# A change to a kernel

A Trainium2 kernel in raw Bass. Each change is traced through the code before it is run; then its result is given, and at the end why.

## The inputs

From the reference program:

~~~python
D_MODEL = 1024
BATCH = 1
SEQ = 256
DEPTH = 1
HG_HEADS = 4
HG_KDIM = 128
HG_VDIM = 128
HG_F = HG_HEADS * HG_KDIM
HG_V = HG_HEADS * HG_VDIM
HG_CHUNK = 64
MLA_HEADS = 8
MLA_NOPE = 64
MLA_ROPE = 32
MLA_VDIM = 64
MLA_QK = MLA_NOPE + MLA_ROPE
MLA_Q_RANK = 256
MLA_KV_RANK = 128
ATTN_BLOCK = 128
ROPE_THETA = 10000.0
N_GROUPS = 8
EXPERTS_PER_GROUP = 8
N_EXPERTS = N_GROUPS * EXPERTS_PER_GROUP
TOP_K = 2
D_EXPERT = 256
MOE_BLOCK = 128
PLE_DIM = 256
EPS = 1e-6
IN_WIDTHS = (HG_F, HG_F, HG_F, HG_V, HG_V, MLA_Q_RANK, MLA_KV_RANK, MLA_ROPE, D_MODEL, D_MODEL)
D_IN = HG_F * 3 + HG_V * 2 + MLA_Q_RANK + MLA_KV_RANK + MLA_ROPE + 2 * D_MODEL
GRID_W = 64
CTX_LEN = 256
CONV_W = 1024
CONV_K = 3
N_HEADS = 16
HEAD_DIM = 64
ATTN_W = N_HEADS * HEAD_DIM
WIN_ROWS_MAX = 8
WIN_COLS = 16
ROPE_BASE = 10000.0
N_BRANCH = 2
IN_SIZES = [CONV_W] * 4 + [ATTN_W] * 4 + [D_MODEL] * N_BRANCH
IN_COLS = sum(IN_SIZES)
K_OFF = 4 * CONV_W + ATTN_W
V_END = 4 * CONV_W + 3 * ATTN_W
def setup_inputs(seed=0):
    out = dict(first_inputs(seed))
    for name, value in second_inputs(seed + 1).items():
        if name != "x":
            out[name + "_2"] = value
    return out
def setup_inputs(seed=0):
    import zlib
    import numpy as np
    out = dict(_drawn_inputs(seed))
    spreads = {}
    factors = {'mla_qa_norm': 3.095,
     'mla_kva_norm': 3.132,
     'q_norm': 4.651,
     'k_norm': 4.314,
     'b_rg': 13.382,
     'b_re': 24.449,
     'conv_b_2': 8.0,
     'rpb_2': 31.596,
     'hg_lb': 3.985,
     'ln_ple': 4.85,
     'b_mod_2': 3.412,
     'post_g_2': 3.894}
    for name, (base, spread) in spreads.items():
        noise = np.random.default_rng([zlib.crc32(name.encode()), seed]).standard_normal(out[name].shape)
        drawn = base * np.exp(spread * noise) if base else spread * noise
        out[name] = __import__('jax').numpy.asarray(drawn.astype(out[name].dtype))
    for name, factor in factors.items():
        out[name] = (out[name] * factor).astype(out[name].dtype)
    return out
~~~

## The kernel

This version passes the check below. Parts that the changes do not touch are left out, as marked.

~~~python
from contextlib import ExitStack
import numpy as np
import concourse.bass as bass
from concourse import mybir
F32 = mybir.dt.float32
I32 = mybir.dt.int32
U8 = mybir.dt.uint8
ALU = mybir.AluOpType
ACT = mybir.ActivationFunctionType
AX_X = mybir.AxisListType.X
P = 128
T = 256
TT = T // P
D = 1024
DK = D // P
# ... lines 16 to 18 left out
MH, NOPE, ROPE, VD = 8, 64, 32, 64
QK = NOPE + ROPE
QR, KVR = 256, 128
NG, EPG = 8, 8
FE = 256
SLOT = 64
# ... lines 25 to 34 left out
VEC_ROWS, _at = {}, 0
for _name, _n in (("pre_g_2", 8), ("b_mod_2", 16), ("conv_w_2", 24), ("conv_b_2", 8), ("c_2", 8), ("c_ctx_2", 8),
                  ("ln_mix", 8), ("ln_ple", 8), ("mla_qa_norm", 2), ("mla_kva_norm", 1), ("hg_lb", 16)):
    VEC_ROWS[_name] = (_at, _n)
    _at += _n
NVEC = _at
# ... lines 41 to 46 left out
def constants():
# ... lines 48 to 62 left out
    half = HD // 2
# ... lines 64 to 67 left out
    ang = where * inv.astype(np.float32)[d % 16][:, None]
    put("cosT", np.cos(ang.astype(np.float64)))
    put("sinT", np.sin(ang.astype(np.float64)))
    qc = i % GW
    start = np.clip(qc - WIN // 2, 0, GW - WIN)
    kc = np.arange(T) % GW
    inside = (kc[None, :] >= start[:, None]) & (kc[None, :] < start[:, None] + WIN)
    put("winmask", np.where(inside, 0.0, -1e30))
    put("invfreq", 10000.0 ** (-np.arange(16, dtype=np.float32) / np.float32(16)))
    put("iota_slot", np.arange(P) % SLOT)
    put("rev8", 8 - np.arange(8))
    put("pick2", i[:, None] % 32 == np.arange(2)[None, :])
    put("row0", (i % 32 == 0)[:, None])
    put("round_id", np.arange(ROUNDS))
    m = np.zeros((P, 6, P), np.float32)
# ... lines 83 to 90 left out
def build(nc, a, out):
    with ExitStack() as ctx:
        sems = {}
        def S(name):
            if name not in sems:
                sems[name] = ctx.enter_context(nc.semaphore(name))
            return sems[name]
        def sb(name, shape, dt=F32):
            return ctx.enter_context(nc.sbuf_tensor(name, shape, dt))
        ring = sb("ring", [P, RING, 2048])
        X = sb("X", [P, TT, D])
        HN = sb("HN", [P, TT, D])
# ... lines 103 to 109 stand in the diff
        RB = sb("RB", [P, 72])
        RW = sb("RW", [P, DK, 72])
        LNM = sb("LNM", [P, DK])
        PG = sb("PG", [P, D])
        POSI = sb("POSI", [P, TT], I32)
        SM = sb("SM", [P, 1200])
        RT = sb("RT", [P, 16], I32)
        sm_at = [0]
        def small(*shape):
            n = int(np.prod(shape))
# ... lines 120 to 126 left out
        AR = sb("AR", [P, 25152])
        def area(at, *shape):
            n = int(np.prod(shape))
            assert at + n <= 25152, (at, shape)
            v = AR[:, at:at + n]
            if len(shape) == 2:
                v = v.rearrange("p (a b) -> p a b", a=shape[0])
            if len(shape) == 3:
                v = v.rearrange("p (a b c) -> p a b c", a=shape[0], b=shape[1])
            if len(shape) == 4:
                v = v.rearrange("p (a b c d) -> p a b c d", a=shape[0], b=shape[1], c=shape[2])
            return v
        def const(name):
            at, n = CONST_COLS[name]
            return CST[:, at:at + n]
        def vec(name, k=0, n=1):
            at = VEC_ROWS[name][0] + k
            return VEC[:, at:at + n]
        def over(ap, *shape):
            return ap.to_broadcast([P] + list(shape))
        ident = const("ident")
# ... lines 148 to 155 left out
        M0 = 12288
        CQ = area(M0, TT, QR)
        CK = area(M0 + 512, TT, 160)
        CQT = area(M0 + 832, 2, T)
        CKT = area(M0 + 1344, T)
        KV = area(M0 + 1600, TT, D)
        QKM = area(M0 + 3648, 2, TT, MH * QK)
        QKT = area(M0 + 6720, MH, 512)
        SQ = area(M0 + 6720, 2, TT * MH, QK)
        PR = area(M0 + 10816, 2, TT, T)
        PT = area(M0 + 11840, 2, TT, T)
        FC = area(M0, GH, T)
        BX = area(1024, GH, T)
        DEC = [(area(M0 + 3648, GH * T), area(M0 + 4672, GH * T)), (area(2048, GH * T), area(M0 + 5696, GH * T))]
# ... lines 170 to 175 stand in the diff
        KC = area(1024, DK, T)
        VC = area(M0 + 10816, TT, D)
        PP = area(3072, TT, D)
        PRAW = area(5120, TT, T)
        PTR = area(5632, 2, T)
        CSQ = area(M0 + 6720, TT, D)
        BGT = area(M0 + 10816, D)
        MRW = area(M0 + 11840, 2, 256)
        E0 = 6144
# ... lines 185 to 206 left out
        V2 = area(E0 + 14352, TT, D)
# ... lines 208 to 216 left out
        MODT = small(16, 2)
        CC = small(DK, 32)
        CSG = small(DK, 2)
        ACOL = small(2, DK)
# ... lines 221 to 223 left out
        ss = {n: small(2) for n in ("x", "hm", "ctx", "ple", "two", "y")}
        rs = {n: small(2) for n in ss}
# ... lines 226 to 243 left out
        B = [ctx.enter_context(nc.psum_tensor(f"bank{i}", [P, 512], F32)) for i in range(8)]
# ... lines 245 to 249 left out
        def fill(src, name, feature=True, ncols=256):
# ... lines 251 to 299 left out
        of = {}
# ... lines 301 to 314 left out
        def wait_result(eng, i):
            n, v = ready_sem(i)
            eng.wait_ge(S(n), v)
        bank_no = [2 + n % 2 if r[0] == "gate" else 1 if r[0] == "yconv" else n % 4 for n, r in enumerate(results)]
        def bank_of(i):
            return B[bank_no[i]]
# ... lines 321 to 332 left out
        beside = area(M0 - 2048, MRING - RING + 2, 2048)
# ... lines 334 to 351 left out
            slot_after.append(slot_sum[_s])
        missing = {moe_slot(j): 16 for j in EXTRA}
        CTX_AT = {(0, 3): 0, (1, 1): 1, (1, 3): 2, (2, 1): 3, (2, 3): 4}
        def ctx_slot(n):
            return extra_slot[n % 2].rearrange("p (k n) -> p k n", k=DK)
        def c_slot(f):
            return (C_BASE + f - NA) % RING
        def slot_of(f):
            return f % RING if f < NA else c_slot(f)
# ... lines 361 to 383 stand in the diff
                dst = expert_slot(j, extra)
                arrived = S("arr_extra") if extra else S(f"arr_m{moe_slot(j)}")
                if kind == "down":
                    src = a["w2"][0, bass.ds(g * EPG + e, 1), :, :].rearrange("o (c p) n -> p (o c) n", p=P)
                    sp.dma_start(dst.rearrange("p (c n) -> p c n", c=2), src).then_inc(arrived, 16)
                else:
                    name = ("w1", "w3")[half]
                    src = a[name][0, bass.ds(g * EPG + e, 1), :, :].rearrange("o (p k) n -> p (o k) n", p=P)
                    sp.dma_start(dst.rearrange("p (k n) -> p k n", k=DK), src).then_inc(arrived, 16)
            for j in (4, 5, 0, 1, 2, 3, 12, 13, 14, 6, 7, 8, 9, 10, 11):
                if j in EXTRA or j < MRING - RING:
                    sp.wait_ge(S("merged"), 4)
                else:
                    sp.wait_ge(S("res_a"), last_result[NA - MRING + j] + 1)
                expert_dma(j, 0, extra=j in EXTRA)
            for j in range(MRING + len(EXTRA), NM):
                sp.wait_ge(S("moe_used"), j - MRING + 1)
                expert_dma(j, 0)
            def context_dma(n):
                if n < 2:
                    sp.wait_ge(S("moe_used"), EXTRA[n] + 1)
                else:
                    sp.wait_ge(S("ctx_ps"), n - 1)
                sp.dma_start(ctx_slot(n), CTX[n][0][0]).then_inc(S(f"arr_ctx{n % 2}"), 16)
            sp.wait_ge(S("table"), 1)
            ctx_behind = {(1, 1): 0, (1, 6): 1, (1, 14): 2, (2, 4): 3, (2, 14): 4}
            for r in (1, 2):
                g = sp.value_load(RT[0:1, r + 1:r + 2], min_val=0, max_val=NG - 1)
                for j in range(NM):
                    sp.wait_ge(S("moe_used"), r * NM + j - MRING + 1)
# ... lines 414 to 416 left out
            rounds = sp.value_load(RT[0:1, 0:1], min_val=4, max_val=ROUNDS)
            with sp.Fori(2, rounds - 1) as r:
                g = sp.value_load(RT[0:1, bass.ds(r + 2, 1)], min_val=0, max_val=NG - 1)
                for j in range(NM):
                    sp.wait_ge(S("moe_used"), r * NM + (NM + j - MRING + 1))
                    expert_dma(j, g)
            used = sp.value_load(RT[0:1, 14:15], min_val=4 * NM - RING, max_val=ROUNDS * NM)
            for f in range(NA, NA + NC_):
                if f - NA < RING:
                    sp.wait_ge(S("moe_used"), used + (f - NA + 1))
                else:
                    sp.wait_ge(S("res_c"), last_result[f - RING] - NRA + 1)
                sp.dma_start(slot_view(f), fills[f][0]).then_inc(S(f"arr_a{slot_of(f)}"), 16)
            for t in range(TT):
                for half in range(2):
                    sp.wait_ge(S("final"), 2 * t + half + 1)
                    c = slice(512 * half, 512 * half + 512)
                    sp.dma_start(out[0, t * P:t * P + P, c], HN[:, t, c]).then_inc(S("stored"), 16)
            sp.wait_ge(S("stored"), 16 * TT * 2)
        def wait_slot(pe, f):
            pe.wait_ge(S(f"arr_a{slot_of(f)}"), 16 * sum(slot_of(g) == slot_of(f) for g in range(f + 1)))
        @block.tensor
        def _(pe):
            def wait_bank(i):
# ... lines 441 to 447 stand in the diff
                if c0 == 0 and 0 in parts:
                    wait_slot(pe, f)
                w, bank = slot_view(f), bank_of(i)
# ... lines 451 to 456 stand in the diff
                        else:
                            mm = pe.matmul(bank[:, part * 256:part * 256 + n], act[:, k, part * P:part * P + P],
                                           w[:, k, c0:c0 + n], start=(k == 0), stop=(k == k_n - 1))
                if 1 in parts:
                    mm.then_inc(S(ready_sem(i)[0]), 1)
            def products(name, act):
                for i in of[name]:
                    product(i, act)
            def turn_rows(src, first_bank=4):
                for k in range(DK):
                    for t in range(TT):
                        mm = pe.transpose(B[first_bank + k // 2][:, (k % 2) * T + t * P:(k % 2) * T + t * P + P], src(k, t), ident)
                    if k % 2 == 1:
# ... lines 470 to 485 stand in the diff
                    pe.transpose(B[4][:, c * T + t * P:c * T + t * P + P], CQ[:, t, c * P:c * P + P], ident)
            for t in range(TT):
                mm = pe.transpose(B[5][:, t * P:t * P + P], CK[:, t, 0:P], ident)
            mm.then_inc(S("lat_ps"), 1)
            pe.wait_ge(S("latT"), 1)
            products("uq", CQT)
            products("ukv", CKT.unsqueeze(1))
            pe.wait_ge(S("silu_c"), 1)
            def modulation(i):
# ... lines 495 to 497 left out
                for k in range(DK):
                    g = k % 4
                    mm = pe.matmul(bank_of(i)[32 * g:32 * g + 32, 0:256], CC[:, k, :], w[:, k, :],
                                   start=(k < 4), stop=(k >= 4))
                mm.then_inc(S("res_a"), 1)
            def modulation_sum(u):
                pe.wait_ge(S("emptied_act"), emptied[of["mod"][u]][1])
                row = MRW[:, u % 2, :]
                if u < 8:
                    for part in range(2):
                        mm = pe.matmul(B[7][:, 4 * u + 2 * part:4 * u + 2 * part + 2], row[:, part * P:part * P + P],
                                       const("pick2"), start=True, stop=True)
                else:
                    mm = pe.matmul(B[5 + (u - 8) // 2][:, (u % 2) * 256:(u % 2) * 256 + 256], const("row0"), row,
# ... lines 512 to 514 left out
            for i in range(of["q"][0], of["gate"][0]):
                if results[i][0] == "mod":
                    modulation(i)
                else:
                    product(i, HT)
                if pending is not None:
# ... lines 521 to 524 left out
            def gate_product(n=1):
                for _ in range(n):
                    i, part = gate_halves.pop(0)
                    product(i, HT, parts=(part,))
            pe.wait_ge(S("mod_in"), 1)
            pe.wait_ge(S("normed"), nth("qk", NORMED))
# ... lines 531 to 597 left out
            def turn_context(j, bank):
                if j == 0:
                    pe.wait_ge(S("normed"), nth("ctx", NORMED))
# ... lines 601 to 605 left out
                mm.then_inc(S("turned"), 1)
# ... lines 607 to 624 left out
            pe.wait_ge(S("normed"), nth("o", NORMED))
# ... lines 626 to 636 left out
            pe.wait_ge(S("emptied_dve"), emptied[of["out"][-1]][1])
# ... lines 638 to 642 left out
            pe.wait_ge(S("small_in"), SMALL)
# ... lines 644 to 682 left out
            def moe_round(r, first=False):
# ... lines 684 to 758 left out
                for t in range(TT):
                    for half in range(2):
                        rows = slice(half * SLOT, half * SLOT + SLOT)
# ... lines 762 to 766 left out
            pe.wait_ge(S("normed"), nth("hm", NORMED))
# ... lines 768 to 784 left out
            pe.wait_ge(S("normed"), nth("two", NORMED))
# ... lines 786 to 827 left out
            conv_out = [(i, part) for i in of["yconv"] for part in range(2)]
            scores2(0)
            for u in range(H2):
                if u + 1 < H2:
                    scores2(u + 1)
                if u % 2 == 0:
                    i, part = conv_out[u // 2]
                    product(i, YA, parts=(part,))
                elif u >= 3:
                    values2(u // 2 - 1)
                for n in (2 * u, 2 * u + 1):
# ... lines 839 to 841 left out
                    for kt in range(4):
                        mm = pe.transpose(B[6 + n % 2][:, kt * P:kt * P + P], PR2[:, n % 4, kt * P:kt * P + P], ident)
# ... lines 844 to 846 left out
            products("yattn", HT)
            pe.wait_ge(S("merged2"), 4)
            for t in range(TT):
                for n, i in enumerate(of["wo"]):
                    _, f, _, _, _ = results[i]
                    if t == 0:
                        wait_slot(pe, f)
                    for k in range(DK):
                        mm = pe.matmul(B[4 * t + n][:, 0:256], GA[:, k, t * P:t * P + P], slot_view(f)[:, k, :],
                                       start=(k == 0), stop=(k == DK - 1))
# ... lines 857 to 865 stand in the diff
                    if k % 2 == 0:
# ... lines 867 to 891 stand in the diff
            act.dma_start(POSI[:], a["positions"].rearrange("o (t p) -> p (o t)", p=P),
                          allow_slow_non_contiguous=True).then_inc(S("small_in"), 16)
            act.dma_start(MSF, a["masks"].rearrange("p a b -> p (a b)"))\
               .then_inc(S("masks_in"), 16)
            act.dma_start(RB[:, 0:8], a["b_rg"][0].partition_broadcast(P)).then_inc(S("small_in"), 16)
            act.dma_start(RB[:, 8:72], a["b_re"][0].partition_broadcast(P)).then_inc(S("small_in"), 16)
            act.dma_start(RW[:, :, 0:8], a["w_rg"][0].rearrange("(p k) n -> p k n", p=P)).then_inc(S("small_in"), 16)
            act.dma_start(RW[:, :, 8:72], a["w_re"][0].rearrange("(p k) n -> p k n", p=P)).then_inc(S("small_in"), 16)
            act.dma_start(LNM[:], a["ln_moe"][0].rearrange("(p k) -> p k", p=P)).then_inc(S("small_in"), 16)
            act.dma_start(PG[:], a["post_g_2"][0].partition_broadcast(P)).then_inc(S("small_in"), 16)
            act.dma_start(BGT[:], a["b_mod_2"][0, 2048:3072].partition_broadcast(P)).then_inc(S("small_in"), 16)
            act.dma_start(HN[:], a["ctx_2"][0].rearrange("(t p) d -> p t d", p=P)).then_inc(S("ctx_in"), 16)
            act.wait_ge(S("cc"), 1)
            nc.scalar.activation(CSG, CC[:, :, 0:2], ACT.Sigmoid).then_inc(S("sig_c"), 1)
            act.wait_ge(S("emptied_dve"), emptied[of["ckv"][0]][1])
            for t in range(TT):
                nc.scalar.activation(CQT[:, t, :], CQ[:, t, :], ACT.Square, accum_out=SSL[:, t:t + 1])
            for t in range(TT):
                ins = nc.scalar.activation(CKT[:, t * P:t * P + P], CK[:, t, 0:P], ACT.Square, accum_out=SSL[:, 2 + t:3 + t])
            ins.then_inc(S("sumsq"), 1)
# ... lines 912 to 914 left out
            for n, i in enumerate(of["f"]):
                wait_result(act, i)
                nc.scalar.activation(SF[:, 2 * n:2 * n + 2, :].rearrange("p a t -> p (a t)"), bank_of(i)[:, :],
                                     ACT.Sigmoid).then_inc(S("emptied_act"), 1)
            act.wait_ge(S("ctx_in"), 16)
            for t in range(TT):
                ins = nc.scalar.activation(CSQ[:, t, :], HN[:, t, :], ACT.Square, accum_out=ss["ctx"][:, t:t + 1])
            ins.then_inc(S("sumsq"), 1)
            for n, i in enumerate(of["ukv"]):
                wait_result(act, i)
                nc.scalar.activation(KV[:, :, 256 * n:256 * n + 256], bank_of(i)[:, :].rearrange("p (t c) -> p t c", t=TT),
                                     ACT.Copy).then_inc(S("emptied_act"), 1)
# ... lines 927 to 929 left out
            for i in range(of["q"][0], of["gate"][0]):
# ... lines 931 to 936 left out
                elif name == "v":
                    nc.scalar.activation(V[:, :, 256 * n:256 * n + 256], bank_of(i)[:, :].rearrange("p (t c) -> p t c", t=TT),
                                         ACT.Copy).then_inc(S("emptied_act"), 1)
# ... lines 940 to 942 left out
                else:
                    if n >= 2:
                        act.wait_ge(S("mod_sum"), n - 1)
                    nc.scalar.activation(MRW[:, n % 2, :], bank_of(i)[:, 0:256], ACT.Copy).then_inc(S("emptied_act"), 1)
                if i == of["mod"][3]:
                    act.wait_ge(S("sumsq"), nth("ctx"))
                    act.wait_ge(S("emptied_dve"), emptied[of["uq"][-1]][1])
                    nc.scalar.activation(SQ[:, 0], QKM[:, 0].rearrange("p t (h d) -> p (t h) d", h=MH), ACT.Square)
                    act.wait_ge(S("km"), 1)
                    nc.scalar.activation(SQ[:, 1], QKM[:, 1].rearrange("p t (h d) -> p (t h) d", h=MH), ACT.Square)\
                      .then_inc(S("sumsq"), 1)
            act.wait_ge(S("fgate"), 1)
            nc.scalar.activation(SF[:, :, :], SF[:, :, :], ACT.Ln).then_inc(S("logf"), 1)
            for h in range(0, MH, 2):
                act.wait_ge(S("qkT_ps"), h + 1)
                nc.scalar.activation(QKT[0:QK, h, :], B[4 + h % 4][0:QK, :], ACT.Copy).then_inc(S("qkT_even"), 1)
            scale = QK ** -0.5
            def context_turned(j):
                act.wait_ge(S("turned"), 4 * nth("ctx", TURNS) - 3 + j)
                for k in (2 * j, 2 * j + 1):
                    nc.scalar.activation(HT[:, k, :], B[6 + j % 2][:, (k % 2) * T:(k % 2) * T + T], ACT.Identity,
                                         scale=ACOL[:, 1, k:k + 1], bias=MODT[:, k, 1:2]).then_inc(S("cT"), 1)
# ... lines 965 to 982 left out
            def gla_exp(n):
                for part in range(2):
                    act.wait_ge(S("gla_dec"), 2 * n + part + 1)
                    nc.scalar.activation(DEC[n % 2][part], DEC[n % 2][part], ACT.Exp).then_inc(S("gla_exp"), 1)
# ... lines 987 to 1013 left out
            nc.scalar.activation(OSQ, OO.rearrange("p t h v -> p (t h) v"), ACT.Square).then_inc(S("sumsq"), 1)
# ... lines 1015 to 1024 left out
            act.wait_ge(S("normed"), nth("o", NORMED))
            act.dma_start(PRAW[:], a["p"][0, 0].rearrange("(t p) d -> p t d", p=P)).then_inc(S("p_in"), 16)
            act.wait_ge(S("emptied_dve"), emptied[of["out"][-1]][1])
            sumsq(X, "hm")
            act.wait_ge(S("small_in"), SMALL)
            turned("hm", "rT_act", lambda k: LNM[:, k:k + 1], RHT)
            act.wait_ge(S("pT_ps"), 1)
            nc.scalar.activation(PTR.rearrange("p a t -> p (a t)"), B[6][:, :], ACT.Copy).then_inc(S("pT"), 1)
            def embedding(n):
                i = of["pp"][n]
                wait_result(act, i)
                nc.scalar.activation(PP[:, :, 256 * n:256 * n + 256], bank_of(i)[:, :].rearrange("p (t c) -> p t c", t=TT),
                                     ACT.Copy).then_inc(S("emptied_act"), 1)
# ... lines 1038 to 1040 left out
            context_keys(0, bank_of(of["kc"][0])).then_inc(S("emptied_act"), 1)
# ... lines 1042 to 1046 left out
            def moe_round(r):
# ... lines 1048 to 1054 left out
                nc.scalar.activation(STR, B[2][:, 0:T], ACT.Copy).then_inc(S("str"), 1)
# ... lines 1056 to 1064 left out
                nc.scalar.activation(YY, B[5][:, :], ACT.Copy).then_inc(S("yy"), 1)
# ... lines 1066 to 1080 left out
            def square_two(n):
                act.wait_ge(S("ple_x"), n + 1)
                for t in range(TT):
                    ins = nc.scalar.activation(HN[:, t, 256 * n:256 * n + 256], X[:, t, 256 * n:256 * n + 256], ACT.Square,
                                               accum_out=SS2[:, t, n:n + 1])
                return ins
            act.wait_ge(S("sumsq"), nth("ple"))
            for n, i in enumerate(of["ple"]):
# ... lines 1089 to 1091 left out
                if n == 0:
                    act.wait_ge(S("rms"), nth("ple"))
                for t in range(TT):
                    ins = nc.scalar.activation(SG[:, n % 2, t, :], bank_of(i)[:, t * 256:t * 256 + 256], ACT.Sigmoid,
                                               scale=rs["ple"][:, t:t + 1])
# ... lines 1097 to 1099 left out
            square_two(3).then_inc(S("sumsq"), 1)
            for n, i in enumerate(of["vc"]):
                wait_result(act, i)
                context_values(2 + n, bank_of(i)).then_inc(S("emptied_act"), 1)
# ... lines 1104 to 1116 left out
            for n, i in enumerate(of["c"]):
                wait_result(act, i)
                nc.scalar.activation(UC[:, 2 * n:2 * n + 2, 1:T + 1], bank_of(i)[:, :].rearrange("p (a t) -> p a t", a=2),
                                     ACT.Copy).then_inc(S("emptied_act"), 1)
            for m, i in enumerate(of["q2"] + of["k2"]):
# ... lines 1122 to 1124 left out
                nc.scalar.activation(RAW[:, m % 2, :], bank_of(i)[:, :], ACT.Copy).then_inc(S("emptied_act"), 1)
            act.wait_ge(S("conv"), 8)
            for n, i in enumerate(of["v2"]):
                wait_result(act, i)
                nc.scalar.activation(V2[:, :, 256 * n:256 * n + 256], bank_of(i)[:, :].rearrange("p (t c) -> p t c", t=TT),
                                     ACT.Copy).then_inc(S("emptied_act"), 1)
            act.wait_ge(S("roped"), 8)
            def exp2(n):
                act.wait_ge(S("na_nmax"), n + 1)
                nc.scalar.activation(PR2[:, n % 4, :], PR2[:, n % 4, :], ACT.Exp, scale=-1.0, bias=NMX2[:, n % 4:n % 4 + 1],
                                     accum_out=SUM2[:, n % 4:n % 4 + 1]).then_inc(S("na_p"), 1)
            def turned_weights(n):
# ... lines 1137 to 1141 left out
                nc.scalar.activation(turned2(c, e)[:, :, t * P:t * P + P],
                                     B[6 + n % 2][:, :].rearrange("p (k q) -> p k q", k=4), ACT.Copy).then_inc(S("na_pt"), 1)
# ... lines 1144 to 1149 left out
            for t in range(TT):
                for n in range(4):
                    act.wait_ge(S("y_gain"), 4 * t + n + 1)
                    nc.scalar.activation(HN[:, t, 256 * n:256 * n + 256], B[4 * t + n][:, 0:256], ACT.Square,
                                         accum_out=SSY[:, t, n:n + 1]).then_inc(S("y_sq"), 1)
# ... lines 1155 to 1172 left out
        def _(pool):
            def power(dst, src, n, tag):
                pool.wait_ge(S("mean_sq"), nth(tag))
                nc.gpsimd.tensor_tensor(dst, src, NHALF[:, 0:n], ALU.pow).then_inc(S("rms"), 1)
# ... lines 1177 to 1181 left out
            for t in range(TT):
                dst = QKM[:, 1, t].rearrange("p (h d) -> p h d", h=MH)
                if t == 0:
                    pool.wait_ge(S("emptied_act"), emptied[of["ukv"][-1]][1])
                    pool.wait_ge(S("emptied_dve"), emptied[of["ckv"][0]][1])
# ... lines 1187 to 1195 left out
            pool.wait_ge(S("sumsq"), nth("qk"))
            pool.wait_ge(S("rms"), nth("qk"))
            pool.wait_ge(S("small_in"), SMALL)
# ... lines 1199 to 1202 left out
            for n, lv in enumerate(LEVELS[:-1]):
# ... lines 1204 to 1208 left out
                if isinstance(lv, int):
# ... lines 1210 to 1217 left out
                    ks = halves(dk)
# ... lines 1219 to 1223 left out
                    nc.gpsimd.tensor_tensor(ks[1], br, b_edge, ALU.subtract).then_inc(S("gla_dec"), 1)
# ... lines 1225 to 1237 left out
            pool.wait_ge(S("rms"), nth("hm"))
# ... lines 1239 to 1242 left out
            ins.then_inc(S("normed"), 1)
# ... lines 1244 to 1252 left out
            for n in range(H2 * TT):
                pool.wait_ge(S(f"bt{n % 4}"), 16 * (n // 4 + 1))
                bm = BM[:, n % 4, T:2 * T]
                nc.gpsimd.tensor_tensor(bm, bm, const("winmask"), ALU.add).then_inc(S("bm"), 1)
# ... lines 1257 to 1259 left out
            for t in range(TT):
                pool.wait_ge(S("y_ms"), t + 1)
                nc.gpsimd.tensor_tensor(rs["y"][:, t:t + 1], ss["y"][:, t:t + 1], NHALF[:, 0:1], ALU.pow).then_inc(S("y_rms"), 1)
        @block.vector
        def _(dve):
# ... lines 1265 to 1270 left out
            def mean_sq(tag, n):
                v = ss[tag]
                dve.wait_ge(S("sumsq"), nth(tag))
                V_.tensor_scalar(v, v, 1.0 / n, EPS, ALU.mult, ALU.add).then_inc(S("mean_sq"), 1)
            def normalize(src, tag, dst=None):
                mean_sq(tag, D)
                dve.wait_ge(S("rms"), nth(tag))
                for t in range(TT):
                    o = HN[:, t, :] if dst is None else dst(t)
                    i_ = src[:, t, :] if dst is None else src[:, t, :].rearrange("p (q k) -> p k q", k=DK)
                    ins = V_.tensor_scalar(o, i_, rs[tag][:, t:t + 1], None, ALU.mult)
                ins.then_inc(S("normed"), 1)
            def turned(tag, done, gain, ks=range(4), bias=None, first_bank=4, dst=HT):
                for k in ks:
                    if k % 2 == 0:
                        dve.wait_ge(S("turned"), 4 * nth(tag, TURNS) - 3 + k // 2)
                    src = B[first_bank + k // 2][:, (k % 2) * T:(k % 2) * T + T]
                    if bias is None:
                        V_.tensor_scalar(dst[:, k, :], src, gain(k), None, ALU.mult).then_inc(S(done), 1)
                    else:
# ... lines 1291 to 1300 stand in the diff
            V_.tensor_tensor(LBF.rearrange("p (d r) -> p d r", d=2), l0, l1, ALU.subtract).then_inc(S("lbd"), 1)
            V_.tensor_tensor(LBR.rearrange("p (d r) -> p d r", d=2), l1, l0, ALU.subtract).then_inc(S("lbd"), 1)
# ... lines 1303 to 1315 stand in the diff
            dve.wait_ge(S("rms"), nth("lat"))
            for t in range(TT):
                V_.tensor_scalar(CQ[:, t, :], CQ[:, t, :], RSL[:, t:t + 1], None, ALU.mult)
                ins = V_.tensor_scalar(CK[:, t, 0:P], CK[:, t, 0:P], RSL[:, 2 + t:3 + t], None, ALU.mult)
            ins.then_inc(S("normed"), 1)
            def silu_result(dst, i, sem, n):
                wait_result(dve, i)
                dve.wait_ge(S(sem), n)
                V_.tensor_tensor(dst, dst, bank_of(i)[:, :] if len(dst.shape) == 2 else tiles(i), ALU.mult)\
                  .then_inc(S("emptied_dve"), 1)
# ... lines 1326 to 1329 left out
            for c in range(2):
                V_.tensor_scalar(CQT[:, c, :], B[4][:, c * T:c * T + T], vec("mla_qa_norm", c), None, ALU.mult)
            V_.tensor_scalar(CKT, B[5][:, 0:T], vec("mla_kva_norm"), None, ALU.mult).then_inc(S("latT"), 1)
            for n, i in enumerate(of["uq"]):
                wait_result(dve, i)
                V_.tensor_copy(QKM[:, 0, :, 256 * n:256 * n + 256], tiles(i)).then_inc(S("emptied_dve"), 1)
            dve.wait_ge(S("small_in"), SMALL)
# ... lines 1337 to 1339 left out
            for t in range(TT):
                ins = V_.tensor_scalar(ANG[:, t, :], const("invfreq"), POSF[:, t:t + 1], None, ALU.mult)
            link(ins)
            magic = 1.5 * 2 ** 23
            link(V_.tensor_scalar(KQ, ANG, 1.0 / (2 * np.pi), magic, ALU.mult, ALU.add))
            link(V_.tensor_scalar(KQ, KQ, magic, None, ALU.subtract))
            c1 = 6.28125
            c2 = float(np.float32(2 * np.pi - c1))
            c3 = float(2 * np.pi - c1 - np.float64(np.float32(c2)))
# ... lines 1349 to 1354 left out
            V_.tensor_scalar(KQ, KQ, -1.0, float(np.pi / 2), ALU.mult, ALU.add).then_inc(S("ang"), 1)
# ... lines 1356 to 1358 left out
            dve.wait_ge(S("rms"), nth("ctx"))
            for t in range(TT):
                ins = V_.tensor_scalar(HN[:, t, :], HN[:, t, :], rs["ctx"][:, t:t + 1], None, ALU.mult)
            ins.then_inc(S("normed"), 1)
# ... lines 1363 to 1369 left out
            dve.wait_ge(S("sumsq"), nth("qk"))
            link(V_.tensor_reduce(SSH, SQ.rearrange("p s a d -> p (s a) d"), AX_X, ALU.add))
            V_.tensor_scalar(SSH, SSH, 1.0 / QK, EPS, ALU.mult, ALU.add).then_inc(S("mean_sq"), 1)
            dve.wait_ge(S("rms"), nth("qk"))
            dve.wait_ge(S("small_in"), SMALL)
            dve.wait_ge(S("sincos"), 1)
            norm_rope(V_, link, 0, M_TMP_Q).then_inc(S("normed"), 1)
            dve.wait_ge(S("normed"), nth("qk", NORMED))
# ... lines 1378 to 1398 left out
            scale = QK ** -0.5
            def mla_max(h):
# ... lines 1401 to 1404 left out
                V_.tensor_scalar(NMX[:, h % 2, :], MX[:, h % 2, :], -scale, None, ALU.mult).then_inc(S("mla_nmax"), 1)
# ... lines 1406 to 1408 left out
            def gate_sums(h):
                V_.tensor_tensor_scan(FC[:, h, :], const("ones"), SF[:, h, :], 0.0, ALU.mult, ALU.add).then_inc(S("fsum"), 1)
                dve.wait_ge(S("fsum"), h + 1)
                V_.memset(BX[:, h, 0:1], 0.0)
                return V_.tensor_tensor_scan(BX[:, h, 1:T], const("ones")[:, 0:T - 1], SF[:, GH + h, 0:T - 1], 0.0,
                                             ALU.mult, ALU.add)
# ... lines 1415 to 1451 left out
            for h in range(MH):
# ... lines 1453 to 1461 left out
                V_.tensor_tensor(OM[:, :, h * VD:h * VD + VD], B[h % 2][:, 0:TT * VD].rearrange("p (t v) -> p t v", t=TT),
                                 over(RSM[:, h % 2, :].unsqueeze(2), TT, VD), ALU.mult).then_inc(S("mla_o"), 1)
# ... lines 1464 to 1474 left out
            dve.wait_ge(S("sumsq"), nth("o"))
            link(V_.tensor_reduce(SSO, OSQ, AX_X, ALU.add))
            V_.tensor_scalar(SSO, SSO, 1.0 / GK, EPS, ALU.mult, ALU.add).then_inc(S("mean_sq"), 1)
            dve.wait_ge(S("rms"), nth("o"))
            dve.wait_ge(S("small_in"), SMALL)
# ... lines 1480 to 1483 left out
            V_.tensor_tensor(oo2, oo2, OG.rearrange("p t c -> p (t c)"), ALU.mult).then_inc(S("normed"), 1)
# ... lines 1485 to 1487 left out
            for n, i in enumerate(of["yb"]):
                wait_result(dve, i)
                V_.tensor_tensor(pair(8, n), pair(8, n), bank_of(i)[:, :], ALU.mult).then_inc(S("emptied_dve"), 1)
            dve.wait_ge(S("gate_sig"), 1)
            for n, i in enumerate(of["ya"]):
                wait_result(dve, i)
                V_.tensor_tensor(pair(0, n), pair(0, n), bank_of(i)[:, :], ALU.mult).then_inc(S("emptied_dve"), 1)
                dve.wait_ge(S("emptied_dve"), emptied[i][1])
                V_.tensor_tensor(pair(0, n), pair(0, n), pair(8, n), ALU.add).then_inc(S("merged"), 1)
            for n, i in enumerate(of["out"]):
                wait_result(dve, i)
                xs = X[:, :, 256 * n:256 * n + 256]
                V_.tensor_tensor(xs, xs, tiles(i), ALU.add).then_inc(S("emptied_dve"), 1)
            mean_sq("hm", D)
            dve.wait_ge(S("small_in"), SMALL)
            turned("hm", "rT_dve", lambda k: LNM[:, k:k + 1], dst=RHT)
            dve.wait_ge(S("logits_ps"), 1)
            dve.wait_ge(S("small_in"), SMALL)
            dve.wait_ge(S("rms"), nth("hm"))
            for t in range(TT):
                ins = V_.scalar_tensor_tensor(out=LGT[:, t, :], in0=B[4][:, 72 * t:72 * t + 72], scalar=rs["hm"][:, t:t + 1],
                                              in1=RB[:], op0=ALU.mult, op1=ALU.add)
# ... lines 1510 to 1519 left out
            V_.tensor_tensor(GEXP, g, over(GMX.unsqueeze(2), TT, 8), ALU.subtract).then_inc(S("gdiff"), 1)
# ... lines 1521 to 1547 left out
            link(V_.tensor_tensor_scan(ENDS, const("ones")[:, 0:8], NR, 0.0, ALU.mult, ALU.add))
# ... lines 1549 to 1568 left out
            def moe_round(r):
# ... lines 1570 to 1574 left out
                for e in range(2):
                    rows = slice(e * SLOT, e * SLOT + SLOT)
# ... lines 1577 to 1615 left out
            dve.wait_ge(S("sumsq"), nth("two"))
            link(V_.tensor_reduce(ss["two"], SS2, AX_X, ALU.add))
# ... lines 1618 to 1623 left out
            def two(tile, n):
# ... lines 1625 to 1627 left out
            for n, i in enumerate(of["b"]):
                wait_result(dve, i)
                dve.wait_ge(S("emptied_dve"), emptied[of["za"][n]][1])
                V_.tensor_tensor(two(YA, n), two(YA, n), bank_of(i)[:, :], ALU.mult).then_inc(S("emptied_dve"), 1)
            for n, i in enumerate(of["xin"]):
# ... lines 1633 to 1635 left out
                V_.tensor_tensor(u, u, bank_of(i)[:, :].rearrange("p (a t) -> p a t", a=2), ALU.mult)\
                  .then_inc(S("emptied_dve"), 1)
            dve.wait_ge(S("emptied_dve"), emptied[of["xin"][-1]][1])
            def conv_chunk(k):
                cv = V2[:, k % 2, 0:T]
                link(V_.tensor_scalar(cv, UC[:, k, 0:T], vec("conv_w_2", k), vec("conv_b_2", k), ALU.mult, ALU.add))
                link(V_.scalar_tensor_tensor(out=cv, in0=UC[:, k, 1:T + 1], scalar=vec("conv_w_2", 8 + k), in1=cv,
                                             op0=ALU.mult, op1=ALU.add))
                link(V_.scalar_tensor_tensor(out=cv, in0=UC[:, k, 2:T + 2], scalar=vec("conv_w_2", 16 + k), in1=cv,
                                             op0=ALU.mult, op1=ALU.add))
                return V_.tensor_tensor(YA[:, k, :], YA[:, k, :], cv, ALU.mult)
            for m in range(8):
                conv_chunk(m).then_inc(S("conv"), 1)
                s = 1.0 if m >= 4 else HD ** -0.5
                dst = two(QT2 if m < 4 else KT2, m % 4)
# ... lines 1651 to 1658 left out
                if m >= 4:
                    V_.tensor_tensor(dst, dst, RTM[:, m % 2, :], ALU.add).then_inc(S("roped"), 1)
                else:
                    link(V_.tensor_tensor(dst, dst, RTM[:, m % 2, :], ALU.add))
                    V_.tensor_scalar(dst, dst, s, None, ALU.mult).then_inc(S("roped"), 1)
            def conv_gate(n):
                i = of["yconv"][n]
                wait_result(dve, i)
                V_.tensor_tensor(two(GA, n), two(GA, n), bank_of(i)[:, :], ALU.mult).then_inc(S("emptied_dve"), 1)
# ... lines 1668 to 1679 left out
            def na_out(c):
                dve.wait_ge(S("na_pv"), c + 1)
                V_.tensor_tensor(HT[:, c, :], B[0][:, 0:T], ZB[:, c, :], ALU.mult).then_inc(S("na_o"), 1)
# ... lines 1683 to 1698 left out
            for n, i in enumerate(of["yattn"]):
                wait_result(dve, i)
                V_.tensor_tensor(two(GB, n), two(GB, n), bank_of(i)[:, :], ALU.mult).then_inc(S("emptied_dve"), 1)
                dve.wait_ge(S("emptied_dve"), emptied[i][1])
                V_.tensor_tensor(two(GA, n), two(GA, n), two(GB, n), ALU.add).then_inc(S("merged2"), 1)
# ... lines 1704 to 1707 left out
            def out_norm(t):
                dve.wait_ge(S("y_sq"), 4 * t + 4)
                link(V_.tensor_reduce(ss["y"][:, t:t + 1], SSY[:, t, :], AX_X, ALU.add))
                V_.tensor_scalar(ss["y"][:, t:t + 1], ss["y"][:, t:t + 1], 1.0 / D, EPS, ALU.mult, ALU.add)\
                  .then_inc(S("y_ms"), 1)
            def out_final(t, half):
                dve.wait_ge(S("y_gain"), 4 * t + 2 * half + 2)
                dve.wait_ge(S("y_rms"), t + 1)
                c = slice(512 * half, 512 * half + 512)
                V_.scalar_tensor_tensor(out=HN[:, t, c], in0=YF[:, t, c], scalar=rs["y"][:, t:t + 1], in1=X[:, t, c],
# ... lines 1718 to 1722 left out
            for half in range(2):
                out_final(0, half)
# ... lines 1725 to 1727 left out
            for half in range(2):
                out_final(1, half)
_NAMES = ["x", "p", "positions", "ln_mix", "w_in", "hg_lb", "hg_onorm", "w_oA", "mla_qa_norm", "mla_kva_norm", "w_uq",
          "w_ukv", "q_norm", "k_norm", "w_oB", "w_out", "ln_moe", "w_rg", "b_rg", "w_re", "b_re", "w1", "w3", "w2",
          "ln_ple", "w_ple_gate", "w_ple_proj", "c_2", "ctx_2", "c_ctx_2", "w_mod_2", "b_mod_2", "pre_g_2", "post_g_2",
          "w_in_2", "conv_w_2", "conv_b_2", "w_out_conv_2", "w_out_attn_2", "w_o_2"]
def kernel(**inputs):
    import concourse.bacc as bacc
    from concourse.bass_utils import run_bass_kernel_spmd
    nc = bacc.Bacc("TRN2", target_bir_lowering=False, num_devices=1)
    arrays = {n: np.ascontiguousarray(inputs[n]) for n in _NAMES}
    rpb = np.asarray(inputs["rpb_2"])[0]
    q, key = np.arange(T)[:, None], np.arange(T)[None, :]
    dr = key // GW - q // GW + 7
    dc = key % GW - q % GW + WIN - 1
    held = (dc >= 0) & (dc < 2 * WIN - 1)
# ... lines 1744 to 1749 stand in the diff
        a[n] = nc.dram_tensor("in_" + n, v.shape, mybir.dt.from_np(v.dtype), kind="ExternalInput").ap()
    out = nc.dram_tensor("out", (1, T, D), F32, kind="ExternalOutput").ap()
    build(nc, a, out)
    r = run_bass_kernel_spmd(nc, [maps], core_ids=[0])
    return r.results[0]["out"]
~~~

## The check

Each version is built for the chip and then run in the instruction-level simulator with its race detector on. The run must end, and the outputs must be finite and agree with the reference within bounds. A version can fail by a data race, a semaphore race, a deadlock, NaN or inf, wrong values, a read of memory that it has not written, or a refusal by the build. The simulator fills memory that was never written with NaN and refuses most reads of bytes that still belong to an earlier tile.

## Change 1, to the kernel above

~~~diff
--- before.py
+++ after.py
@@ -103,7 +103,6 @@
         HT = sb("HT", [P, DK, T])
         CST = sb("CST", [P, NCONST])
         MSK = sb("MSK", [P, 6, P], U8)
-        VROW = sb("VROW", [P, P])
         VEC = sb("VEC", [P, NVEC])
         QKN = sb("QKN", [P, 2, QK])
         ONB = sb("ONB", [P, GK])
@@ -170,6 +169,8 @@
         AD = area(M0 + 6720, 2, GH, P)
         AXX = area(M0 + 7744, 2, GH, P)
         OO = area(M0 + 8768, TT, GH, GK)
+        XT = area(M0 + 6720, DK, T)
+        DG = area(M0 + 8768, TT, P)
         OSQ = area(M0, TT * GH, GK)
         OTG = area(M0 + 2048, GH, T)
         OTM = area(M0 + 3072, GH, T)
@@ -361,23 +362,26 @@
         def slot_view(f):
             _, k, n = fills[f]
             return ring[:, slot_of(f), 0:k * n].rearrange("p (k n) -> p k n", k=k)
-        EARLY, SMALL = 16 * 12, 16 * 11
+        EARLY, SMALL = 16, 16 * 11
         NORMS = ["x", "lat", "ctx", "qk", "o", "hm", "ple", "two", "y"]
-        NORMED = [n for n in NORMS if n not in ("ple", "y")]
-        TURNS = ["x", "ctx", "hm", "ple", "two"]
+        NORMED = [n for n in NORMS if n not in ("x", "ple", "y")]
+        TURNS = ["ctx", "hm", "ple", "two"]
         def nth(tag, seq=NORMS):
             return seq.index(tag) + 1
         block = ctx.enter_context(nc.Block())
         @block.sync
         def _(sp):
-            for t in range(TT):
-                sp.dma_start(X[:, t, :], a["x"][0, t * P:t * P + P, :]).then_inc(S(f"x_in{t}"), 16)
-            sp.dma_start(CST[:], a["consts"]).then_inc(S("early_in"), 16)
+            for half in range(2):
+                ks = slice(4 * half, 4 * half + 4)
+                sp.dma_start(XT[:, ks, :], a["xT"][:, ks, :]).then_inc(S(f"x_in{half}"), 16)
             def stream_a():
                 for f in range(NA):
                     if f >= RING:
                         sp.wait_ge(S("res_a"), last_result[f - RING] + 1)
                     sp.dma_start(slot_view(f), fills[f][0]).then_inc(S(f"arr_a{slot_of(f)}"), 16)
+                    if f == 0:
+                        sp.dma_start(X[:], a["x"][0].rearrange("(t p) d -> p t d", p=P)).then_inc(S("xrow_in"), 16)
+                        sp.dma_start(CST[:], a["consts"]).then_inc(S("early_in"), 16)
             stream_a()
             def expert_dma(j, g, extra=False):
                 kind, e, half = moe_order[j]
@@ -441,7 +445,7 @@
                 if bank_before(i) is not None:
                     e, n = emptied[bank_before(i)]
                     pe.wait_ge(S("emptied_" + e), n)
-            def product(i, act, first=None, parts=(0, 1)):
+            def product(i, act, first=None, parts=(0, 1), ahead=None):
                 name, f, c0, feature, n = results[i]
                 if first is None and 0 in parts:
                     wait_bank(i)
@@ -451,6 +455,8 @@
                 k_n = fills[f][1]
                 for part in parts:
                     for k in range(k_n):
+                        if ahead is not None and part == 0:
+                            ahead(k)
                         if feature:
                             mm = pe.matmul(bank[:, part * T:part * T + T], w[:, k, c0 + part * P:c0 + part * P + P],
                                            act[:, k, :], start=(k == 0), stop=(k == k_n - 1))
@@ -470,16 +476,17 @@
                         mm.then_inc(S("turned"), 1)
             def cols(tile):
                 return lambda k, t: tile[:, t, k * P:k * P + P]
-            pe.wait_ge(S("early_in"), EARLY)
-            pe.wait_ge(S("early_in"), EARLY)
-            pe.transpose(B[0][:, 0:NVEC], VROW[0:NVEC, :], ident[0:NVEC, 0:NVEC]).then_inc(S("vec_ps"), 1)
-            pe.wait_ge(S("normed"), nth("x", NORMED))
-            turn_rows(cols(HN))
-            pe.wait_ge(S("hT_dve"), 4)
-            pe.wait_ge(S("hT_act"), 4)
-            products("cq", HT)
-            products("ckv", HT)
-            products("f", HT)
+            for name in ("cq", "ckv"):
+                for i in of[name]:
+                    product(i, XT, ahead=(lambda k: pe.wait_ge(S("hT_dve" if k < 4 else "hT_act"), k % 4 + 1))
+                            if name == "cq" else None)
+            pe.wait_ge(S("diag"), 1)
+            for t in range(TT):
+                mm = pe.matmul(B[7][:, t * P:t * P + P], const("ones")[:, 0:P], DG[:, t, :], start=True, stop=True)
+            mm.then_inc(S("vec_ps"), 1)
+            for i in of["f"]:
+                product(i, HT, ahead=(lambda k: pe.wait_ge(S("vec"), k // 2 + 1) if k % 2 == 0 else None)
+                        if i == of["f"][0] else None)
             pe.wait_ge(S("normed"), nth("lat", NORMED))
             for c in range(2):
                 for t in range(TT):
@@ -857,9 +864,9 @@
                     mm.then_inc(S("wo_ps"), 1)
         @block.scalar
         def _(act):
-            def sumsq(src, tag):
+            def sumsq(src, tag, squares=HN):
                 for t in range(TT):
-                    ins = nc.scalar.activation(HN[:, t, :], src[:, t, :], ACT.Square, accum_out=ss[tag][:, t:t + 1])
+                    ins = nc.scalar.activation(squares[:, t, :], src[:, t, :], ACT.Square, accum_out=ss[tag][:, t:t + 1])
                 ins.then_inc(S("sumsq"), 1)
             def turned(tag, done, gain, dst=HT):
                 for k in range(4, 8):
@@ -867,25 +874,13 @@
                         act.wait_ge(S("turned"), 4 * nth(tag, TURNS) - 3 + k // 2)
                     nc.scalar.activation(dst[:, k, :], B[4 + k // 2][:, (k % 2) * T:(k % 2) * T + T], ACT.Copy,
                                          scale=gain(k)).then_inc(S(done), 1)
-            for name, (row, n) in VEC_ROWS.items():
-                v = a[name]
-                if name == "b_mod_2":
-                    src = v[0, 0:2048].rearrange("(r p) -> r p", p=P)
-                elif name == "conv_w_2":
-                    src = v[0].rearrange("k (r p) -> (k r) p", p=P)
-                elif name == "hg_lb":
-                    src = v.rearrange("d j (r p) -> (d j r) p", p=P)
-                elif name == "c_ctx_2":
-                    src = v.rearrange("(r p) -> r p", p=P)
-                else:
-                    src = v[0].rearrange("(r p) -> r p", p=P)
-                act.dma_start(VROW[row:row + n, :], src).then_inc(S("early_in"), 16)
-            for t in range(TT):
-                act.wait_ge(S(f"x_in{t}"), 16)
-                ins = nc.scalar.activation(HN[:, t, :], X[:, t, :], ACT.Square, accum_out=ss["x"][:, t:t + 1])
-            ins.then_inc(S("sumsq"), 1)
-            act.wait_ge(S("vec"), 1)
-            turned("x", "hT_act", lambda k: vec("ln_mix", k))
+            act.dma_start(VEC[:], a["vecs"]).then_inc(S("vec_in"), 16)
+            act.wait_ge(S("vec_in"), 16)
+            act.wait_ge(S("x_in1"), 16)
+            for k in range(4, 8):
+                nc.scalar.activation(XT[:, k, :], XT[:, k, :], ACT.Copy, scale=vec("ln_mix", k)).then_inc(S("hT_act"), 1)
+            act.wait_ge(S("xrow_in"), 16)
+            sumsq(X, "x", KV)
             act.dma_start(QKN[:, 0, :], a["q_norm"][0].partition_broadcast(P)).then_inc(S("small_in"), 16)
             act.dma_start(QKN[:, 1, :], a["k_norm"][0].partition_broadcast(P)).then_inc(S("small_in"), 16)
             act.dma_start(ONB[:], a["hg_onorm"][0].partition_broadcast(P)).then_inc(S("small_in"), 16)
@@ -1291,10 +1286,10 @@
                         V_.tensor_scalar(HT[:, k, :], src, gain(k), bias(k), ALU.mult, ALU.add).then_inc(S(done), 1)
             def tiles(i):
                 return bank_of(i)[:, :].rearrange("p (t c) -> p t c", t=TT)
-            normalize(X, "x")
-            dve.wait_ge(S("vec_ps"), 1)
-            V_.tensor_copy(VEC[:], B[0][:, 0:NVEC]).then_inc(S("vec"), 1)
-            dve.wait_ge(S("vec"), 1)
+            dve.wait_ge(S("vec_in"), 16)
+            dve.wait_ge(S("x_in0"), 16)
+            for k in range(4):
+                V_.tensor_scalar(XT[:, k, :], XT[:, k, :], vec("ln_mix", k), None, ALU.mult).then_inc(S("hT_dve"), 1)
             at = VEC_ROWS["hg_lb"][0]
             lbv = VEC[:, at:at + 16].rearrange("p (d j r) -> p d j r", d=2, j=2)
             l0, l1 = lbv[:, :, 0, :], lbv[:, :, 1, :]
@@ -1303,13 +1298,23 @@
             link(V_.memset(CC, 0.0))
             V_.tensor_copy(CC[:, :, 0], vec("c_2", 0, 8))
             V_.tensor_copy(CC[:, :, 1], vec("c_ctx_2", 0, 8)).then_inc(S("cc"), 1)
-            turned("x", "hT_dve", lambda k: vec("ln_mix", k))
-            i = of["cq"][0]
-            wait_result(dve, i)
-            V_.tensor_copy(CQ[:, :, :], tiles(i)).then_inc(S("emptied_dve"), 1)
-            i = of["ckv"][0]
-            wait_result(dve, i)
-            V_.tensor_copy(CK[:, :, :], tiles(i)[:, :, 0:160]).then_inc(S("emptied_dve"), 1)
+            mean_sq("x", D)
+            dve.wait_ge(S("rms"), nth("x"))
+            dve.wait_ge(S("early_in"), EARLY)
+            for t in range(TT):
+                ins = V_.tensor_scalar(DG[:, t, :], ident, rs["x"][:, t:t + 1], None, ALU.mult)
+            ins.then_inc(S("diag"), 1)
+            for i, dst, n in ((of["cq"][0], CQ, 256), (of["ckv"][0], CK, 160)):
+                wait_result(dve, i)
+                for t in range(TT):
+                    ins = V_.tensor_scalar(dst[:, t, :], bank_of(i)[:, t * 256:t * 256 + n], rs["x"][:, t:t + 1], None,
+                                           ALU.mult)
+                ins.then_inc(S("emptied_dve"), 1)
+            dve.wait_ge(S("vec_ps"), 1)
+            dve.wait_ge(S("hT_act"), 4)
+            for k in range(0, DK, 2):
+                V_.tensor_tensor(HT[:, k:k + 2, :], XT[:, k:k + 2, :], over(B[7][:, 0:T].unsqueeze(1), 2, T), ALU.mult)\
+                  .then_inc(S("vec"), 1)
             dve.wait_ge(S("sumsq"), nth("lat"))
             V_.tensor_scalar(SSL[:, 0:2], SSL[:, 0:2], 1.0 / QR, EPS, ALU.mult, ALU.add)
             V_.tensor_scalar(SSL[:, 2:4], SSL[:, 2:4], 1.0 / KVR, EPS, ALU.mult, ALU.add).then_inc(S("mean_sq"), 1)
@@ -1744,6 +1749,11 @@
     table = np.where(held[None], rpb[:, dr, np.clip(dc, 0, 2 * WIN - 2)], np.zeros((), rpb.dtype))
     arrays["bias"] = table
     arrays["consts"], arrays["masks"] = constants()
+    arrays["xT"] = arrays["x"][0].T.reshape(DK, P, T).transpose(1, 0, 2)
+    rows = {n: arrays[n].reshape(-1, P) for n in VEC_ROWS}
+    arrays["vecs"] = np.concatenate([rows[n][:VEC_ROWS[n][1]] for n in VEC_ROWS]).T
+    for n in ("xT", "vecs"):
+        arrays[n] = np.ascontiguousarray(arrays[n])
     a, maps = {}, {}
     for n, v in arrays.items():
         maps["in_" + n] = v
~~~

### Trace

1. Hunks, in order.
 - VROW is dropped, which frees 512 B per partition.
 - XT = area(M0+6720, 8, 256) and DG = area(M0+8768, 2, 128) are new names inside AR.
 - EARLY goes from 192 to 16. "x" leaves NORMED and TURNS.
 - SP loads XT in two halves (x_in0, x_in1). X (xrow_in) and CST (early_in) follow fill 0.
 - product gains `ahead`, called at part 0.
 - PE loses the VEC transpose and turn_rows of HN. cq and ckv read XT. Two ones×DG matmuls go to B[7]. f reads HT behind vec.
 - sumsq gains `squares`. ACT loads VEC by one DMA, scales XT 4..7 and squares X into KV.
 - DVE scales XT 0..3, builds DG, scales CQ and CK on evacuation, and writes HT from XT and B[7].
 - The host adds xT and vecs.

2. Host layouts. Previously HT[p,k,t] was the transpose of columns k*128+p, so x[t, 128k+p]. `x[0].T.reshape(DK,P,T).transpose(1,0,2)` gives the same element at [p,k,t]. For vecs, the row counts are 8,16,24,8,8,8,8,8,2,1,16, giving 107 = NVEC. b_mod_2 has 24 rows and is cut to its first 16, as the old `v[0, 0:2048]`. conv_w_2 flattens as (k r), hg_lb as (d j r). The transpose gives [128,107], the shape of VEC. Both arrays are made contiguous and are added before the dram_tensor loop, so the names exist.

3. Is the algebra kept? The row factor rs[t] commutes with the product over d. cq and ckv from gain-scaled XT have tokens on partitions, so `rs["x"][:, t:t+1]` is the right per-partition scalar. For B[7], out[i,j] = sum over p of 1·DG[p,t,j] = rs of token t*128+j, on all partitions. HT = XT times that along the free axis equals the old HT. "ones" is at least T wide, as gate_sums uses it against SF[:, h, :].

4. Semaphore totals. early_in receives one DMA: 16 = EARLY. small_in has QKN 2, ONB 1, POSI 1, RB 2, RW 2, LNM 1, PG 1, BGT 1 = 11 = SMALL. hT_dve still receives 4 and hT_act 4, so later cumulative counts do not shift. "normed" loses one increment with "x" gone from NORMED; "turned" loses four, and `4 * nth(tag, TURNS) - 3` drops by four. sumsq, mean_sq and rms keep "x" in NORMS, and x still comes first on ACT and DVE. The Pool lines that call power are left out.

5. PE waits by hand. cq part 0: k=0 waits hT_dve 1, k=3 waits 4, k=4 waits hT_act 1, k=7 waits 4. Part 1 and ckv follow on the same queue. For f[0], k=0,2,4,6 wait vec 1,2,3,4; each vec step writes two k of HT, so k=1 and k=7 are covered. Both conditional expressions around the lambdas parse as intended.

6. Is there a cycle? ACT needs vec_in, x_in1, then xrow_in, which SP issues after fill 0 with no wait. Then sumsq 1, mean_sq, Pool rms, DVE diag. DVE builds DG before waiting for cq. PE does cq and ckv, neither needing DVE beyond hT_dve, then waits diag. DVE empties both banks, then waits vec_ps. PE gives it, then f waits vec. Every edge goes forward.

7. Same-engine dependencies on DVE. The Trainium skill's VectorE page says a same-engine read-after-write can read stale bytes without a semaphore. DVE writes XT 0..3 and later reads them for HT, and does not itself wait hT_dve. Yet PE waits hT_dve 4 before cq part 0 finishes, and DVE's `wait_result(dve, i)` for cq waits for PE. That closes the order. ss["x"] is updated, Pool reads it after mean_sq, and DVE reads rs after rms. CQ and CK writes reach ACT through emptied_dve, and DVE rewrites CQ only after rms "lat". DG goes to PE by diag. VEC comes by DMA behind vec_in, waited by both DVE and ACT.

8. ACT half. XT 4..7 is read by DVE after `hT_act` 4. The squares write KV, M0+1600 to M0+3648; CQ, CK, CQT and CKT end at M0+1600, so they are clear. ACT rewrites KV for ukv after waiting on results that descend from sumsq "x" through diag, so the write-after-write is ordered. HN now has no writer before the ctx_2 DMA, so that DMA meets no old reader.

9. Aliases of XT, M0+6720 to M0+8768, and DG to M0+9024. CSQ covers exactly XT. Its first write follows ACT's wait on every f result; f[0] needs vec 4, after DVE's last read, and PE's cq and ckv reads precede f. SQ and QKT come later still. BGT's DMA starts at M0+10816, above DG. DVE's uq copies land at M0+3648 and up, ending at M0+5184. Could SF overlap XT? Its line is left out, but its first write follows f[0], hence all XT reads.

10. PSUM. cq and ckv banks lie in 0..3 by bank_no, while B[7] is outside that ring. The second ones matmul has start=True in the same bank; per the Trainium skill's PSUM page that clears bits, not data, so t=0 survives. DVE reads B[7] only after vec_ps, and PE cannot pass f[0] without vec 4, so modulation_sum's and the score writes to B[7] come after the reads. DVE's reads of the cq bank run beside PE work in ckv's bank or B[7]. Reuse by later f goes through emptied_dve, still one increment per result, on the second instruction of each pair.

11. Operand legality. HT's tensor_tensor has XT in SBUF and one PSUM input broadcast with step 0, which is the single PSUM tensor input allowed. All operands start at partition 0, so no quadrant mismatch arises. The ones matmul has a 128-column stationary and 128 output columns.

12. Readers that lost a wait. PE's ident and ones reads after the removed early_in waits follow diag, which DVE raises after its own `early_in` wait. Pool's CK work waits on emptied_dve of ckv, also after it. The residual X is behind xrow_in through ACT's sumsq. Any hidden wait on vec 1 would still be satisfied and would follow vec_in.

13. Weighing. No fault is found in printed lines. The riskiest new access is DVE's reread of its own XT without a direct wait, closed by `wait_result(dve, i)` for cq over PE's hT_dve waits. Next is CSQ on XT, closed by ACT's wait on the f results. Remaining doubt is in lines left out, such as Pool's first power calls. The forecast is a pass.

Verdict before the run: it passes the check (chance of passing: 86 in 100).

### Result

The version passed the check.

## Why change 1 passed

A near version failed with a data race:

~~~text
RaceCondition: Single-core race (core 0)
WRITE(HN) without proper synchronization with prior op WRITE(HN) which is Activation instruction #6, but this WRITE is only synchronized with Activation instructions through #0. The current op is SDMA packets on HWDGE queue of Activation (qActDynamicHW) engines 0,1,2,3,4,5,6,7,8,9,10,11,12,13,14,15 (#13 on engine 0).
Prior Instruction I-4070 : ACT Activation wait:S[xrow_in]>=16 out=[dt.float32@HN_set:[[2048, 128], [1, 1024]], dt.float32@SM_set+368:[[1200, 128], [1, 1]]] in=[dt.float32@X_set:[[2048, 128], [1, 1024]], 0, 1, 0] func=ActivationFunctionType.Square 
[cut]
~~~

From that version to this one:

~~~diff
--- before.py
+++ after.py
@@ -865,7 +865,7 @@
         @block.scalar
         def _(act):
-            def sumsq(src, tag):
+            def sumsq(src, tag, squares=HN):
                 for t in range(TT):
-                    ins = nc.scalar.activation(HN[:, t, :], src[:, t, :], ACT.Square, accum_out=ss[tag][:, t:t + 1])
+                    ins = nc.scalar.activation(squares[:, t, :], src[:, t, :], ACT.Square, accum_out=ss[tag][:, t:t + 1])
                 ins.then_inc(S("sumsq"), 1)
             def turned(tag, done, gain, dst=HT):
@@ -881,5 +881,5 @@
                 nc.scalar.activation(XT[:, k, :], XT[:, k, :], ACT.Copy, scale=vec("ln_mix", k)).then_inc(S("hT_act"), 1)
             act.wait_ge(S("xrow_in"), 16)
-            sumsq(X, "x")
+            sumsq(X, "x", KV)
             act.dma_start(QKN[:, 0, :], a["q_norm"][0].partition_broadcast(P)).then_inc(S("small_in"), 16)
             act.dma_start(QKN[:, 1, :], a["k_norm"][0].partition_broadcast(P)).then_inc(S("small_in"), 16)
~~~

The change removes the chain that used to stand between ACT's first squares and ACT's own later `act.dma_start(HN[:], a["ctx_2"]...)`. Before, DVE's `normalize(X, "x")` rewrote HN after waiting on sumsq, and `turned("x", "hT_act", ...)` on ACT waited for "turned", which came from PE's transposes of that HN. So the DMA was issued behind a semaphore path from the squares.

In the changed code ACT squares X and then starts DMAs with no wait on anything that descends from sumsq. If the squares went to HN, the ctx_2 load would be an unordered second write. The near version does exactly that: its `sumsq(X, "x")` writes HN. The message names the Activation instruction behind `S[xrow_in]>=16` with output HN, and SDMA packets on the Activation queue writing HN, ordered only against Activation instructions through #0.

`sumsq(X, "x", KV)` removes the shared buffer. KV, from M0+1600 to M0+3648, touches neither CK below it nor QKM above it. Its next printed writer is ACT's ukv copy, after `wait_result(act, i)`: PE reaches ukv only after diag, and DVE raises diag after mean_sq "x", which waits for sumsq. That ACT's program order alone does not order its write before a DMA that it starts is what the message shows.

On a chip. No chip run of this version is shown, and a pass in the simulator leaves that open.

The trace in hindsight. The forecast was right. Step 8 decided it: it saw that the squares go to KV, that HN has no earlier writer before the ctx_2 DMA, and that the ukv rewrite descends from diag. It did not say that squares into HN would race, and step 13 ranked the DVE reread of XT as riskiest, not this.

Step 5 gives the waits as the code has them: `ahead` runs at part 0 only, and part 1 follows on the same queue. 

Step 2 rests on the test shapes of the inputs, step 9 leaves SF's place open, and step 12 guesses at hidden vec waits. The pass settles these for the simulator, along with the left-out Pool power call of step 4.

To carry over. When a change removes a wait between an engine's compute write and a DMA that the same engine starts into the same buffer, check that some semaphore path from the write still reaches the DMA, that an explicit drain of that engine stands between them, or that the write now goes elsewhere.
